# A change to a kernel

A Trainium2 kernel in raw Bass. Each change is traced through the code before it is run; then its result is given, and at the end why.

## The inputs

From the reference program:

~~~python
D_MODEL = 2048
BATCH = 1
SEQ = 256
DEPTH = 1
DEC_BATCH = 8
DEC_SEQ = 4
PAST_LEN = 256
PAGE_SIZE = 128
N_HEADS = 16
N_KV_HEADS = 4
GROUP = N_HEADS // N_KV_HEADS
HEAD_DIM = 64
CMP_STRIDE = 16
CMP_LEN = 2 * CMP_STRIDE
SEL_LEN = 64
N_SEL = 16
WINDOW = 512
Q_BLOCK = 128
FORCE_BONUS = 1e3
N_BUCKETS = 32
MAX_DISTANCE = 128
D_RNN = 1024
N_RNN_BLOCKS = 16
RNN_BLOCK = D_RNN // N_RNN_BLOCKS
CONV_WIDTH = 4
LRU_C = 8.0
D_FF = ((8 * D_MODEL + 3 * 256 - 1) // (3 * 256)) * 256
ALPHA = (2.0 * DEPTH) ** 0.25
BETA = (8.0 * DEPTH) ** -0.25
Q_W = N_HEADS * HEAD_DIM
KV_W = 2 * N_KV_HEADS * HEAD_DIM
IN_SPLITS = (Q_W, KV_W, KV_W, KV_W, 3 * N_HEADS, D_RNN, D_RNN, 2 * D_MODEL)
N_IN = Q_W + 3 * KV_W + 3 * N_HEADS + 2 * D_RNN + 2 * D_MODEL
kernel_name = 'nsa_rglru_hybrid_step'
~~~

The reference program's inputs, by name, type and shape:

~~~text
x_prompt: float32 [1, 256, 2048]
x_sample: float32 [8, 4, 2048]
c_prompt: float32 [1, 2048]
c_sample: float32 [8, 2048]
cache_cmp_kv: float32 [1, 20, 128, 2, 4, 64]
cache_slc_kv: float32 [1, 20, 128, 2, 4, 64]
cache_win_kv: float32 [1, 8, 256, 2, 4, 64]
state_conv: float32 [1, 8, 3, 1024]
state_rnn_h: float32 [1, 8, 1024]
page_table: int32 [8, 2]
rel_bias: float32 [32, 16]
w_ada: float32 [1, 2048, 12288]
b_ada: float32 [1, 12288]
w_in: float32 [1, 2048, 8752]
b_in: float32 [1, 8752]
cmp_pos: float32 [1, 2, 32, 64]
cmp_w1: float32 [1, 2, 32, 64, 64]
cmp_w2: float32 [1, 2, 64, 64]
w_attn_o: float32 [1, 1024, 2048]
conv_w: float32 [1, 4, 1024]
conv_b: float32 [1, 1024]
lru_wa: float32 [1, 16, 64, 64]
lru_ba: float32 [1, 1024]
lru_wi: float32 [1, 16, 64, 64]
lru_bi: float32 [1, 1024]
lru_lambda: float32 [1, 1024]
w_rnn_o: float32 [1, 1024, 2048]
w_out: float32 [1, 2048, 2048]
w_ffn_in: float32 [1, 2048, 11264]
w_ffn_out: float32 [1, 5632, 2048]
ln_g: float32 [1, 2, 2048]
ln_b: float32 [1, 2, 2048]
~~~

## The kernel

This version passes the check below. Parts that the changes do not touch are left out, as marked.

~~~python
from contextlib import ExitStack
import concourse.bass as bass
from concourse import mybir
F32 = mybir.dt.float32
F32R = mybir.dt.float32r
I32 = mybir.dt.int32
ACT = mybir.ActivationFunctionType
ALU = mybir.AluOpType
AX = mybir.AxisListType
P = 128
D = 2048
DC = D // P
TP, DEC_B, DEC_S = 256, 8, 4
TS = DEC_B * DEC_S
T = TP + TS
# ... lines 16 to 18 left out
H, KVH, HD = 16, 4, 64
NP_ = 8
PAST, PAGE = 256, 128
STRIDE, CMP = 16, 32
CHUNKS = PAST // STRIDE
NCMP = CHUNKS - 1
DR = 1024
RC = DR // P
# ... lines 27 to 35 left out
UNIT = DC * P
# ... lines 37 to 41 left out
RV = 512
BZ = 384
NADA = 6 * DC
class Stage:
    def __init__(self, pattern, n, r0, g0, a0=0):
        self.n, self.r0, self.g0, self.a0, self.U = n, r0, g0, a0, len(pattern)
        self.G = [p for p, c in enumerate(pattern) if c == "G"]
        self.A = [p for p, c in enumerate(pattern) if c == "A"]
        assert (n == 1 or self.U % RAW_SLOTS == 0) and len(self.G) % 2 == 0
        self.r_end, self.g_end, self.a_end = r0 + n * self.U, g0 + n * len(self.G), a0 + n * len(self.A)
    def raw(self, i, pos):
        k = i * (self.U // RAW_SLOTS) + (self.r0 + pos) // RAW_SLOTS
        return (self.r0 + pos) % RAW_SLOTS, k
    def rawG(self, i, j):
        n = len(self.G)
# ... lines 57 to 75 stand in the diff
FOUT[0] = Stage("GGGG", 8, FIN[0].r_end, FIN[0].g_end)
FIN[1] = Stage("GGGG", 11, FOUT[0].r_end, FOUT[0].g_end)
FOUT[1] = Stage("GGGG", 8, FIN[1].r_end, FIN[1].g_end)
G1, SH2, SC2, G2 = range(4)
assert NEXT.a_end == NADA
O_FIN = [FIRST.g0, FIN[0].g_end + 16]
O_NEXT, O_REST = NEXT.g0, FIN[0].g0
O_FOUT = [FIN[0].g_end, FIN[0].g_end + 16 + 2 * HALF]
class Chain:
    def __init__(self, eng, sem):
        self.eng, self.sem, self.n, self.i, self.per = eng, sem, 0, None, 0
# ... lines 87 to 91 left out
    def mark(self, ins):
        ins.then_inc(self.sem, 1)
# ... lines 94 to 98 left out
    def wait(self, value):
        self.eng.wait_ge(self.sem, value)
    def __call__(self, ins):
        self.wait(self.mark(ins))
def build(nc, a, out):
    with ExitStack() as ctx:
        def sem(name):
            return ctx.enter_context(nc.semaphore(name))
# ... lines 107 to 110 left out
        relrow = dram("relrow", [H * RV])
# ... lines 112 to 114 left out
        whi = [sbuf(ctx, f"whi{e}", [P, UNIT], F32R) for e in range(2)]
        wlo = [sbuf(ctx, f"wlo{e}", [P, UNIT], F32R) for e in range(2)]
# ... lines 117 to 128 left out
        bank = [ctx.enter_context(nc.psum_tensor(f"bank{b}", [P, 512], F32)) for b in range(8)]
        pz = ExitStack()
        ohr = sbuf(pz, "ohr", [33, 4 + RV])
        rel1 = sbuf(pz, "rel1", [33, H])
        selt = sbuf(pz, "selt", [33, DEC_S, P])
# ... lines 134 to 146 left out
        biasS = sbuf(s1, "biasS", [P, PAST + DEC_S])
        biasCS = sbuf(s1, "biasCS", [P, NCMP])
        late = sbuf(s1, "late", [P, 2 * NCMP + 2 * DC])
        maskC = late[:, 0:2 * NCMP].rearrange("p (q n) -> p q n", q=2)
        btanh = late[:, 2 * NCMP:2 * NCMP + 2 * DC]
# ... lines 152 to 154 left out
        ptab = sbuf(s1, "ptab", [1, 2 * DEC_B], I32)
# ... lines 156 to 158 left out
        xt = sbuf(p0, "xt", [P, DC, T])
        xm = sbuf(p0, "xm", [P, 2, 2, T])
        cond = sbuf(p0, "cond", [P, DC, NSEQ])
        rrow = sbuf(p0, "rrow", [H, RV])
# ... lines 163 to 178 left out
        gb = sbuf(p1, "gb", [6 * NP_, 1])
        wad = sbuf(p1, "wad", [P, 2, RC, HD])
        sp = sbuf(p1, "sp", [P, 6, RC])
        early = sbuf(p1, "early", [P, NP_ + 12 + 10 * RC + 4 * RC * DEC_B])
# ... lines 183 to 211 left out
        ohi = sbuf(p3, "ohi", [P, NP_, T], F32R)
        olo = sbuf(p3, "olo", [P, NP_, T], F32R)
# ... lines 214 to 239 left out
        raw_in = [sem(f"raw_in{s}") for s in range(RAW_SLOTS)]
        raw_used = [sem(f"raw_used{s}") for s in range(RAW_SLOTS)]
        hi_done = sem("hi_done")
        unit_done = sem("unit_done")
        acc_free = [sem("acc_free0"), sem("acc_free1")]
# ... lines 245 to 252 stand in the diff
        relrow_out = sem("relrow_out")
        mod_f, mod_hi, mod_lo = sem("mod_f"), sem("mod_hi"), sem("mod_lo")
        gate_t, gt_ok = sem("gate_t"), sem("gt_ok")
        g_out, g_in = sem("g_out"), sem("g_in")
        vt_mm, vt_ok = sem("vt_mm"), sem("vt_ok")
        rows_in, rows_cp, w1_in, cmp_mm, cmp_act = sem("rows_in"), sem("rows_cp"), [sem("w1k_in"), sem("w1v_in")], sem("cmp_mm"), sem("cmp_act")
        tail_cp, cmp_sum = sem("tail_cp"), sem("cmp_sum")
        w2_mm, kc_ok = sem("w2_mm"), sem("kc_ok")
        st_pre, st_conv = sem("st_pre"), sem("st_conv")
        conv_ok, rgate_mm, rg_act, q_ok, sq_ok, y_ok = (sem(n) for n in (
            "conv_ok", "rgate_mm", "rg_act", "q_ok", "sq_ok", "y_ok"))
        gy_ok, wc_ok = sem("gy_ok"), sem("wc_ok")
        bz_in, k_in, v_in, staged, scored, p_set = (sem(n) for n in (
            "bz_in", "k_in", "v_in", "staged", "scored", "p_set"))
        s_read, exped, p_ok, pt_mm, pt_act, pt_dve, pv_mm, o_ok = (sem(n) for n in (
            "s_read", "exped", "p_ok", "pt_mm", "pt_act", "pt_dve", "pv_mm", "o_ok"))
        mg_out, mgl_in = [sem("mg_out0"), sem("mg_out1")], [sem("mgl_in0"), sem("mgl_in1")]
        osp_hi, osp_lo, m_add, m_hi, m_ok = sem("osp_hi"), sem("osp_lo"), sem("m_add"), sem("m_hi"), sem("m_ok")
        z_ok, zs_add, ln_mean, ln_c, ln_sq, ln_var, ln_std, ln_n, ln_out = (sem(n) for n in (
            "z_ok", "zs_add", "ln_mean", "ln_c", "ln_sq", "ln_var", "ln_std", "ln_n", "ln_out"))
        ln_m0, sq_add, ln_d, ln_v, ln_r, ln_db, ln_rb = (sem(n) for n in (
            "ln_m0", "sq_add", "ln_d", "ln_v", "ln_r", "ln_db", "ln_rb"))
        z_pre, z_res, mod_p, ln_set, ln_bs, ln_pc, ln_pn = (sem(n) for n in (
            "z_pre", "z_res", "mod_p", "ln_set", "ln_bs", "ln_pc", "ln_pn"))
        h_hi, h_lo = sem("h_hi"), sem("h_lo")
        ln_last = sem("ln_last")
        stored, y_out = sem("stored"), sem("y_out")
        dve_c, pool_c, act_c = sem("dve_c"), sem("pool_c"), sem("act_c")
        def f32(ap):
            return ap.bitcast(F32)
        def split_hi(act, st_, i, j, size=UNIT):
            s, k = st_.rawG(i, j)
            e = (st_.g0 + j) % 2
            act.wait_ge(raw_in[s], k * 16 + 16)
            after(act, unit_done, st_.g(i, j) - 1)
            nc.scalar.copy(whi[e][:, 0:size], raw[:, s, 0:size]).then_inc(hi_done, 1)
        def split_lo(dve, st_, i, j, size=UNIT):
            s, k = st_.rawG(i, j)
            e = (st_.g0 + j) % 2
            dve.wait_ge(hi_done, st_.g(i, j) + 1)
            nc.vector.tensor_tensor(wlo[e][:, 0:size], raw[:, s, 0:size], f32(whi[e][:, 0:size]),
                                    ALU.subtract).then_inc(raw_used[s], 1)
# ... lines 295 to 298 left out
        def raw_of(n):
            if n < 16:
                return OUT.raw(n // 4, n % 4)
            return FIRST.raw(0, n - 16) if n < 20 else NEXT.raw(0, 0)
        last_user = {17: 12, 18: 13, 19: 14, 20: 15}
        def split_hi_n(act, n):
# ... lines 305 to 307 left out
            act.wait_ge(unit_done, OUT.g0 + user + 1)
# ... lines 309 to 323 left out
        def kv_written(eng):
            read_out(eng, KVS.g0, KVS.n - 1, 4, 3)
# ... lines 326 to 330 left out
        def grp(t, c0, n):
            return t[:, c0:c0 + n, TP:T].rearrange("p c (b s) -> p c b s", s=DEC_S)
        ORDER = (0, 1, 2, 6, 3, 4, 7, 5)
        def over(q):
            return z[:, 2 * q:2 * q + 2, :]
# ... lines 336 to 342 stand in the diff
        def _(sp):
            def load(st_, i, pos, first=False):
                s, k = st_.raw(i, pos)
                if not first:
                    sp.wait_ge(raw_used[s], k)
                if st_ in FOUT:
                    r = i * st_.U + (pos + st_.n * st_.U * FOUT.index(st_))
                    sp.dma_start(raw[:, s, 0:KUNIT], a["w_ffn_out_units"][r]).then_inc(raw_in[s], 16)
                else:
                    r0 = st_.r0 - (FOUT[0].n * FOUT[0].U if st_ is FIN[1] else 0)
                    r = i * st_.U + (r0 + pos)
                    sp.dma_start(raw[:, s], a["w_units"][r]).then_inc(raw_in[s], 16)
            sp.dma_start(cond[:], a["cond"]).then_inc(c_in, 16)
            for pos in range(INIT.U):
                if pos in INIT.A:
# ... lines 358 to 364 stand in the diff
            for st_ in (QS, KVS, RNN, MRG, CMB, OUT, FIRST, NEXT, FIN[0], FOUT[0], FIN[1], FOUT[1]):
                if st_.n == 1:
# ... lines 367 to 369 left out
                with sp.Fori(0, st_.n) as i:
                    for pos in range(st_.U):
                        load(st_, i, pos)
            for n, q in enumerate(ORDER):
                if n < 7:
                    sp.wait_ge(ln_out, 2 * n + 2)
                else:
                    sp.wait_ge(ln_out, 15)
                    sp.wait_ge(ln_last, 1)
                sp.dma_start(out["y"][:, 2 * q:2 * q + 2, :], z[:, 2 * q:2 * q + 2, :]).then_inc(y_out, 16)
            sp.wait_ge(y_out, 16 * 8)
            sp.wait_ge(stored, 16 * 3)
        @block.gpsimd
        def _(pool):
# ... lines 384 to 386 left out
            for n, (dst, v) in enumerate(((condp, 0.0), (selt, 0.0), (rel1[32:33, :], 1.0),
                           (w2b, 0.0), (wcur, 0.0), (ones, 1.0 / D), (epst, EPS), (gs, 0.0))):
                one(pool.memset(dst if isinstance(dst, bass.AP) else dst[:], v), pool_set, n + 1)
            pool.wait_ge(bias_ok, 1)
            pool.dma_start(relrow.rearrange("(h y) -> h y", h=H), rrow[:]).then_inc(relrow_out, 16)
            pool.wait_ge(relrow_out, 16)
            pool.wait_ge(mod_lo, 8)
            for h in range(2):
                half = slice(64 * h, 64 * h + 64)
                pool.dma_start(w2b[half, :, half], a["cmp_w2"].rearrange("k d e -> d k e")).then_inc(w_in_s, 16)
                for w, name in enumerate(("lru_wa", "lru_wi")):
                    pool.dma_start(wad[half, w],
                                   a[name].rearrange("(c a) d e -> a d c e", a=2)[h]).then_inc(w_in_s, 16)
# ... lines 400 to 414 left out
            pool.wait_ge(b_in, SMALL)
            pool.wait_ge(unit_done, QS.g0 + 2)
# ... lines 417 to 420 left out
            pool.tensor_copy(gTs[:].rearrange("c (s b) -> c s b", s=DEC_S),
                             gT[:, TP:T].rearrange("c (b s) -> c s b", s=DEC_S)).then_inc(pool_c, 1)
# ... lines 423 to 454 left out
            pool.wait_ge(w_in_s, 16 * 6)
# ... lines 456 to 470 left out
            def load_keys(t):
# ... lines 472 to 474 left out
                pool.dma_start(ks[:, 1, :, 0:PAST], a["win_k"][t]).then_inc(k_in, 16)
# ... lines 476 to 499 left out
            for n in range(2 * DC):
                read_out(pool, MRG.g0, n // 4, 4, n % 4)
# ... lines 502 to 522 left out
            pool.dma_start(z[:], a["x"]).then_inc(z_in, 16)
# ... lines 524 to 527 left out
            for n, q in enumerate((6, 7)):
# ... lines 529 to 531 left out
                if n == 0:
                    pool.wait_ge(ln_bs, 2)
                pool.wait_ge(ln_pc, n + 1)
# ... lines 535 to 557 stand in the diff
                    pe.wait_ge(raw_in[s], k * 16 + 16)
                    for q in range(4):
                        ins = pe.matmul(bank[6][32 * q:32 * q + 32, :], condp[:, 4 * q + u % 4, :],
                                        raw[:, s, q * 512:(q + 1) * 512], start=u % 4 == 0, stop=u % 4 == 3)
                    ins.then_inc(raw_used[s], 1)
            def a_turn(q):
                pe.wait_ge(ada_cp, q + 1)
                for e in range(4):
                    ins = pe.matmul(bank[6][:, 16 * e:16 * e + NSEQ], adp[:, e, :], selq[:], start=True, stop=True)
                ins.then_inc(ada_t, 1)
            def a_part(st_, i, u):
                s, k = st_.raw(i, st_.A[u])
                n = st_.a0 + i * len(st_.A) + u - INIT.a_end
                group, kc = n // DC, n % DC
                pe.wait_ge(raw_in[s], k * 16 + 16)
                if kc == 0:
                    pe.wait_ge(ada_cp, 8 + group - 1) if group > 1 else pe.wait_ge(ada_out, 8)
                for q in range(4):
# ... lines 576 to 587 stand in the diff
                pe.wait_ge(mod_lo, q + 1)
                s, k = INIT.rawG(0, q)
                pe.wait_ge(raw_used[s], k + 1)
                wt = (whi[q % 2], wlo[q % 2])
                for u in range(EARLY):
                    for c in range(2):
# ... lines 594 to 630 stand in the diff
            ins.then_inc(gate_t, 1)
            kv_written(pe)
            for br in range(2):
# ... lines 634 to 642 left out
            def compress(kv):
                pe.wait_ge(w1_in[kv], 16)
                pe.wait_ge(w_in_s, 16 * 6)
# ... lines 646 to 650 left out
                after(pe, rg_act, (RNN.n - 1) * 2 * kv)
                rows = cmp_rows[:].rearrange("p r (k l n) -> p (r k) l n", k=2, l=STRIDE)
                for l in range(STRIDE):
                    for tap in range(2):
                        for h in range(2):
                            half = slice(64 * h, 64 * h + 64)
                            to = half if tap == 0 else slice(64 - 64 * h, 128 - 64 * h)
# ... lines 658 to 660 left out
            def compress_out(kv):
# ... lines 662 to 664 left out
                else:
                    for g2 in range(2):
                        cols_ = slice(g2 * P, (g2 + 1) * P)
# ... lines 668 to 670 left out
                            ins = pe.matmul(bank[4][64 * h:64 * h + NCMP, cols_], hv[:, g2, DEC_B, :], w2b[:, 1, :],
                                            start=True, stop=True)
                    ins.then_inc(w2_mm, 1)
# ... lines 674 to 680 stand in the diff
                        compress(kv)
                    if kv is not None and j == 1:
                        compress_out(kv)
# ... lines 684 to 693 left out
            for i in range(1, RNN.n - 1):
                recurrent(i)
            recurrent(RNN.n - 1, 1)
            pe.wait_ge(kc_ok, 3)
            def score(t):
                g2 = t // 4
                halves = [(h, slice(64 * h, 64 * h + 64)) for h in range(2)]
                for h, half in halves:
                    pe.matmul(bank[4 + h][:, 0:TP], qT[half, t, 0:P], kvT[half, 1:3, g2, 0:P], start=True, stop=True)
                for qt in range(2):
                    c0 = TP + NCMP * qt
                    for h, half in halves:
                        ins = pe.matmul(bank[4 + h][:, c0:c0 + NCMP], qT[half, t, qt * P:(qt + 1) * P], kcT[half, g2, DEC_B, :],
# ... lines 707 to 714 left out
                for br in range(2):
                    for g in range(KVH):
# ... lines 717 to 740 left out
            def weigh(t):
# ... lines 742 to 759 left out
                for g_ in range(2):
                    pair = [(g, bank[7][64 * (g % 2):64 * (g % 2) + 64, g_ * 16:g_ * 16 + 16], slice(64 * g, 64 * g + 64))
# ... lines 762 to 771 left out
            for n in range(2 * DC):
                b = (MRG.g0 + n) % 2
                pe.wait_ge(acc_free[b], (MRG.g0 + n) // 2)
                g_unit(MRG, n // 4, n % 4, DC, [(b, 0, *X, 0, True, True)])
                if n == 0:
                    group_turn(SH2)
                if n == 1:
                    pe.wait_ge(ada_out, 8 + SH2 + 1)
# ... lines 780 to 785 left out
            def merge(i):
                for j in range(4):
                    b = (CMB.g0 + j) % 2
                    pe.wait_ge(acc_free[b], i * 2 + (CMB.g0 + j) // 2)
                    ready = None
                    if i == 0 and j == 0:
                        def ready(kk):
# ... lines 793 to 799 stand in the diff
                pe.wait_ge(zs_add, 14 * n + 8)
                pe.matmul(bank[2][:, 0:T], ones[:], zsum[:], start=True, stop=True).then_inc(ln_mean, 1)
            def out_unit(n, ready=None):
# ... lines 803 to 806 left out
                three(w_of(n), DC, [(b, 0, *X, 0, True, True)], ready).then_inc(unit_done, 1)
            for n in range(16):
                out_unit(n, (lambda kk: pe.wait_ge(m_ok, kk + 1)) if n == 0 else None)
# ... lines 810 to 840 left out
            norm(0, lambda m: [a_part(FIRST, 0, u) for u in ((0,) if m == 0 else (1, 2, 3))])
            last = (FIRST.g0 + 3) % 2
# ... lines 843 to 846 left out
            pe.wait_ge(acc_free[last], (FIRST.g0 + 1 - last) // 2)
            for kk in range(DC):
                if kk % 2 == 0:
                    pe.wait_ge(mod_lo, 8 + kk // 2 + 1)
                for u in range(4):
                    ins = step(bank[first_bank[u]][:, 0:T], w_of(16 + u), slice(kk * P, (kk + 1) * P), X, kk,
                               kk == 0, kk == DC - 1)
                    if kk == DC - 1:
                        ins.then_inc(unit_done, 1)
            for i in range(NEXT.n):
                for j in range(4):
# ... lines 858 to 860 left out
                    if i == 0 and j == 0:
                        s, k = raw_of(20)
                        pe.wait_ge(raw_used[s], k + 1)
# ... lines 864 to 870 stand in the diff
                    for j in range(4):
                        b = (o0 + j) % 2
                        pe.wait_ge(acc_free[b], i * 2 + (o0 + j) // 2)
                        g_unit(FIN[half], i, j, DC, [(b, 0, *X, 0, True, True)])
# ... lines 875 to 877 left out
                def fout(i):
                    for j in range(4):
# ... lines 880 to 884 left out
                        g_unit(FOUT[half], i, j, KS, [(b, 0, hhi, hlo, KS * (j % 2), j % 2 == 0, j % 2 == 1)])
# ... lines 886 to 894 left out
                    with pe.Fori(5, FOUT[1].n) as i:
                        fout(i)
# ... lines 897 to 908 stand in the diff
                after(act, ada_t, i * (len(st_.A) // 4) + (st_.a0 // 4 + m))
                act.wait_ge(raw_used[s], k + 1)
# ... lines 911 to 915 left out
                nc.scalar.copy(adp[:].rearrange("p e n -> p (e n)"), bank[6 + group % 2][:]).then_inc(ada_cp, 1)
            def mod_high(n, tm, q, slot):
# ... lines 918 to 925 stand in the diff
                    nc.scalar.activation(sp[:, 1, :], sp[:, 0, :], ACT.Exp, scale=-1.0).then_inc(act_set, 1)
            split_hi(act, QS, 0, 0)
            for j in range(2):
                split_hi(act, QS, 0, j + 1)
                if j == 0:
                    act.wait_ge(unit_done, QS.g0 + 1)
                    nc.scalar.activation(gT[:], bank[0][0:48, 0:T], ACT.Sigmoid, bias=gb[:]).then_inc(acc_free[0], 1)
            with act.Fori(0, KVS.n) as i:
                for j in range(4):
                    split_hi(act, KVS, i, j + 1)
            group_copy(KVS, G1)
            def compress_act(kv):
# ... lines 938 to 943 left out
                dst = hk[:] if kv == 0 else hv[:].rearrange("p g s n -> p (g s n)")
                nc.scalar.activation(dst, hsum[:, 0:n], ACT.Silu, bias=hsum[:, n:n + 1]).then_inc(cmp_act, 1)
            def compress_copy(kv):
# ... lines 947 to 950 left out
                else:
                    nc.scalar.copy(vcs[:], bank[5][0:DEC_B * NCMP, 0:256])
                    for h in range(2):
                        rows = slice(64 * h, 64 * h + NCMP)
                        ins = nc.scalar.copy(vcp[rows, :], bank[4][rows, 0:256])
                    ins.then_inc(kc_ok, 1)
            act.wait_ge(dve_set, 3)
            def recurrent(i, kv=None):
                for j in range(4):
# ... lines 960 to 970 left out
                    if j % 2:
                        act.wait_ge(unit_done, RNN.g(i, j) + 1)
# ... lines 973 to 986 left out
                        nc.scalar.activation(av[:, 0:L], rg[:, 0:L], ACT.Exp, scale=sp[:, 5, bass.ds(c, 1)],
                                             bias=sp[:, 5, bass.ds(c, 1)]).then_inc(gy_ok, 1)
# ... lines 989 to 995 left out
            def merge_gate(n):
                b = (MRG.g0 + n) % 2
                act.wait_ge(unit_done, MRG.g0 + n + 1)
                after(act, mg_out[n % 2], 16 * (n // 2))
                nc.scalar.activation(mg[:, n % 2], bank[b][:, 0:T], ACT.Tanh, scale=0.5,
                                     bias=btanh[:, n:n + 1]).then_inc(acc_free[b], 1)
# ... lines 1002 to 1024 left out
            for n in range(2 * DC):
# ... lines 1026 to 1032 left out
                if n == 2 * DC - 1:
                    act.wait_ge(o_ok, 16)
                    for dst, src in ((ohi, qT), (yhi, yv)):
                        for q in range(4):
                            nc.scalar.copy(dst[:, 2 * q:2 * q + 2, :], src[:, 2 * q:2 * q + 2, :]).then_inc(osp_hi, 1)
            merge_gate(2 * DC - 1)
            with act.Fori(0, CMB.n) as i:
# ... lines 1040 to 1044 left out
                act.wait_ge(z_in, 16)
# ... lines 1046 to 1048 left out
            def squares(n, c):
                z0, c0, a0 = 32 * n, 8 * n, 7 * n
                def square(dst, c, size=2):
                    return nc.scalar.activation(dst, z[:, c:c + size, :], ACT.Square).then_inc(ln_sq, 1)
# ... lines 1053 to 1055 left out
                elif c == 10:
                    act.wait_ge(ln_c, c0 + 2)
                    square(sqsum[:], 0)
                    act.wait_ge(ln_c, c0 + 3)
                    square(sq[:, 0], 2)
                elif c == 11:
                    act.wait_ge(z_ok, z0 + 10)
                    square(sq[:, 1], 8)
                    act.wait_ge(ln_c, c0 + 5)
                    act.wait_ge(sq_add, a0 + 1)
                    square(sq[:, 0], 4)
                elif c == 12:
                    act.wait_ge(ln_c, c0 + 6)
# ... lines 1069 to 1106 left out
            for j in range(4):
                act.wait_ge(unit_done, FIRST.g0 + 4)
# ... lines 1109 to 1114 left out
            def fin_act(st_, o0, c0, i, last):
                for j in range(4):
# ... lines 1117 to 1119 left out
                    act.wait_ge(unit_done, st_.g(i, j) + 1)
# ... lines 1121 to 1130 left out
            for half in range(2):
                def fin(i, last):
                    fin_act(FIN[half], (O_REST, O_FIN[1])[half], (8, HALF)[half], i, last)
                def fout(i, last):
                    for j in range(4):
                        if last and j == 3:
                            if half == 0:
                                split_hi(act, FOUT[half], i, j + 1, UNIT)
                        else:
                            split_hi(act, FOUT[half], i, j + 1, KUNIT)
# ... lines 1141 to 1166 left out
                    nc.scalar.activation(z[:, c, :], z[:, c, :], ACT.Identity, scale=lnp[:, 1, 0, c:c + 1],
                                         bias=lnp[:, 1, 1, c:c + 1]).then_inc(ln_out, 1)
        @block.vector
# ... lines 1170 to 1175 stand in the diff
            gate1 = bada[:, 2 * DC:3 * DC]
            v.tensor_scalar(gate1, gate1, 1.0, None, ALU.add)
            rest = bada[:, 4 * DC:6 * DC]
            ch(v.tensor_scalar(rest, rest, 1.0, None, ALU.add))
            def a_out(q):
                dve.wait_ge(ada_t, q + 1)
                v.tensor_tensor(ada[:, bass.ds(q * 4, 4), :], bank[6][:, 0:64].rearrange("p (e s) -> p e s", e=4)[:, :, 0:NSEQ],
                                bc(bada[:, bass.ds(q * 4, 4)], NSEQ), ALU.add).then_inc(ada_out, 1)
            def group_out(group):
                dve.wait_ge(ada_t, 8 + group + 1)
                first = (2 + group) * DC
                v.tensor_tensor(ada[:, first:first + DC, :].rearrange("p (q e) s -> p e q s", e=4),
                                bank[4][:].rearrange("p (e q s) -> p e q s", e=4, q=4)[:, :, :, 0:NSEQ],
                                bc(bada[:, first:first + DC].rearrange("p (q e) -> p e q", e=4), NSEQ),
                                ALU.add).then_inc(ada_out, 1)
            def mod_full(n, src, tm, q, slot):
# ... lines 1192 to 1198 left out
                cols_ = src[:, bass.ds(q * 2, 2), TP:T].rearrange("p c (b s) -> p c b s", s=DEC_S)
                ch(v.tensor_tensor(new, cols_, bc(ada[:, bass.ds(scale, 2), 1:NSEQ], DEC_S), ALU.mult))
                v.tensor_tensor(new, new, bc(ada[:, bass.ds(shift, 2), 1:NSEQ], DEC_S), ALU.add).then_inc(mod_f, 1)
# ... lines 1202 to 1206 left out
            def softplus():
                lam = lrup[:, 3, :]
                ch(v.tensor_scalar(sp[:, 1, :], lam, -1.0, None, ALU.mult))
                v.tensor_tensor(sp[:, 0, :], lam, sp[:, 1, :], ALU.max).then_inc(dve_set, 1)
                dve.wait_ge(act_set, 1)
                e_, z_, z2, s_ = sp[:, 1, :], sp[:, 2, :], sp[:, 3, :], sp[:, 4, :]
# ... lines 1213 to 1219 left out
                ch(v.scalar_tensor_tensor(s_, s_, 1.0, z_, ALU.add, ALU.mult))
                ch(v.tensor_scalar(e_, lam, -1.0, 0.0, ALU.mult, ALU.max))
                ch(v.scalar_tensor_tensor(s_, s_, 2.0, e_, ALU.mult, ALU.add))
# ... lines 1223 to 1249 stand in the diff
            for u in range(EARLY):
                ins = v.tensor_scalar(qT[:, u, :], bank[EARLY_BANK[u]][:, 0:T], qb[:, u:u + 1], SCALE, ALU.add, ALU.mult)
                if u < 2:
                    ins.then_inc(acc_free[u], INIT.g_end // 2)
            for j in range(2):
                split_lo(dve, QS, 0, j + 1)
            dve.wait_ge(unit_done, QS.g0 + 2)
            v.tensor_scalar(qT[:, EARLY, :], bank[1][:, 0:T], qb[:, EARLY:EARLY + 1], SCALE, ALU.add, ALU.mult).then_inc(acc_free[1], 1)
            with dve.Fori(0, KVS.n) as i:
                for j in range(4):
                    b = (KVS.g0 + j) % 2
                    split_lo(dve, KVS, i, j + 1)
                    dve.wait_ge(unit_done, KVS.g(i, j) + 1)
# ... lines 1263 to 1270 left out
            def chain_rnn(c):
# ... lines 1272 to 1284 left out
                v.tensor_tensor(yv[:, bass.ds(c, 1), TP:T].squeeze(1).rearrange("p (b s) -> p b s", s=DEC_S), starts(th, 4),
                                gy[:, TP:T].rearrange("p (b s) -> p b s", s=DEC_S), ALU.mult).then_inc(y_ok, 1)
            def compress_sum(kv):
# ... lines 1288 to 1290 left out
                late = tail[:].rearrange("p (r n) -> p r n", n=CHUNKS)
                v.tensor_tensor(hsum[:].rearrange("p (r n) -> p r n", n=NCMP), lead[:, :, 0:NCMP], late[:, :, 1:CHUNKS],
                                ALU.add).then_inc(cmp_sum, 1)
            def recurrent(i, before=True, kv=None):
                for j in range(4):
# ... lines 1296 to 1303 left out
                    if j % 2 == 0:
                        b = (RNN.g0 + j) % 2
                        dve.wait_ge(unit_done, RNN.g(i, j) + 1)
# ... lines 1307 to 1334 left out
            def weighed(t):
# ... lines 1336 to 1338 left out
                v.tensor_copy(qT[:, :, t * DEC_S + TP:(t + 1) * DEC_S + TP],
                              bank[7][:, 0:32].rearrange("p (c s) -> p c s", s=DEC_S)).then_inc(o_ok, 2)
            pc4 = pcs[:, :, 0:NCMP].rearrange("p (q h) n -> p q h n", q=2)
            def scored_first(t):
# ... lines 1343 to 1346 left out
                for h in range(2):
                    for q in range(2):
                        x0 = CMP - 1 + P * (1 - q)
                        c0 = TP + NCMP * q
# ... lines 1351 to 1424 left out
            with dve.Fori(0, CMB.n) as i:
                for j in range(4):
# ... lines 1427 to 1429 left out
                    dve.wait_ge(unit_done, CMB.g(i, j) + 1)
# ... lines 1431 to 1440 left out
            def gated(o0, i, per, j, g, z0):
# ... lines 1442 to 1445 left out
                v.tensor_tensor(zt[:].rearrange("p (b s) -> p b s", s=DEC_S),
                                bank[b][:, TP:T].rearrange("p (b s) -> p b s", s=DEC_S),
                                bc(ada[:, bass.ds(n + g, 1), 1:NSEQ].squeeze(1), DEC_S), ALU.mult).then_inc(acc_free[b], 1)
# ... lines 1449 to 1454 left out
            def shifted(n, c):
                c0, a0, s0 = 8 * n, 7 * n, 9 * n
# ... lines 1457 to 1462 left out
                if c == 9:
# ... lines 1464 to 1466 left out
                    dve.wait_ge(ln_c, c0 + 3)
                elif c == 10:
                    for q in (5, 2, 3):
                        center(q)
                    dve.wait_ge(ln_c, c0 + 6)
                elif c == 11:
# ... lines 1473 to 1475 left out
                    dve.wait_ge(ln_c, c0 + 8)
# ... lines 1477 to 1497 left out
            for c in range(16):
# ... lines 1499 to 1502 left out
                if c == 2:
                    dve.wait_ge(ada_out, 8 + SC2 + 1)
# ... lines 1505 to 1510 left out
                dve.wait_ge(unit_done, OUT.g0 + c + 1)
# ... lines 1512 to 1532 left out
            def mod_sample(q):
# ... lines 1534 to 1539 left out
                v.tensor_tensor(new, new, bc(ada[:, 3 * DC + 2 * q:3 * DC + 2 * q + 2, 1:NSEQ], DEC_S), ALU.add).then_inc(mod_f, 1)
# ... lines 1541 to 1560 left out
            dve.wait_ge(unit_done, FIRST.g0 + 4)
            for j in (1, 3):
                fin_dve(bank[3 if j == 1 else (FIRST.g0 + 3) % 2], FIRST.g0, 0, 0, j)
            with dve.Fori(0, NEXT.n) as i:
                for j in range(4):
                    split_lo(dve, NEXT, i, j + 1)
                    if j % 2:
                        dve.wait_ge(unit_done, NEXT.g(i, j) + 1)
                        fin_dve(bank[(O_NEXT + j) % 2], O_NEXT, 2, i, j)
            ch(v.memset(zsum[:], 0.0))
            for half in range(2):
                def fin(i, last):
                    o0 = (O_REST, O_FIN[1])[half]
                    for j in range(4):
                        split_lo(dve, FIN[half], i, j + 1, KUNIT if last and j == 3 else UNIT)
                        if j % 2:
                            dve.wait_ge(unit_done, FIN[half].g(i, j) + 1)
                            fin_dve(bank[(o0 + j) % 2], o0, (8, HALF)[half], i, j)
                def fout(i, last):
                    for j in range(4):
# ... lines 1581 to 1585 left out
                        if j % 2:
                            late = half == 1 and isinstance(i, int)
                            if late:
                                shifted(1, 2 * i + j // 2)
                            dve.wait_ge(unit_done, FOUT[half].g(i, j) + 1)
# ... lines 1591 to 1598 left out
                if half == 0:
                    group_out(G2)
                    dve.wait_ge(ada_out, 8 + G2 + 1)
# ... lines 1602 to 1700 left out
    ins = {
        "w_units": units, "w_ffn_out_units": fo, "x": feat(x), "cond": feat(c),
        "keep": flat(cols(b_ada[0])[:, ada_order], selq,
                     np.stack([np.stack([cols(ln_g[0][n]), cols(ln_b[0][n])], 1) for n in range(2)], 1),
                     np.eye(P, dtype=np.float32)),
        "ohr": one_hot(259 - np.arange(4 + RV)), "rel": rel_bias[:, heads.reshape(-1)],
# ... lines 1707 to 1724 left out
    ins, n_phys = lay_out(**{k: np.asarray(v) for k, v in inputs.items()})
# ... lines 1726 to 1742 left out
~~~

## The check

Each version is built for the chip and then run in the instruction-level simulator with its race detector on. The run must end, and the outputs must be finite and agree with the reference within bounds. A version can fail by a data race, a semaphore race, a deadlock, NaN or inf, wrong values, a read of memory that it has not written, or a refusal by the build. The simulator fills memory that was never written with NaN and refuses most reads of bytes that still belong to an earlier tile.

## Change 1, to the kernel above

~~~diff
--- before.py
+++ after.py
@@ -57,19 +57,19 @@
         return self.raw(i, self.U * (j // n) + self.G[j % n])
     def g(self, i, j):
         return i * len(self.G) + (self.g0 + j)
-INIT = Stage("AAAAG" * 8, 1, 0, 0, 0)
+INIT = Stage("AAAAG" * 7 + "GAAAA", 1, 0, 0, 0)
 EARLY = 7
 QS = Stage("GAAGAA", 1, INIT.r_end, INIT.g_end, INIT.a_end)
-KVS = Stage("GAGAGAGA", 3, QS.r_end, QS.g_end, QS.a_end)
-RNN = Stage("GAGAGAGA", 4, KVS.r_end, KVS.g_end, KVS.a_end)
+KVS = Stage("GGAAGGAA", 3, QS.r_end, QS.g_end, QS.a_end)
+RNN = Stage("GGAAGGAA", 4, KVS.r_end, KVS.g_end, KVS.a_end)
 MRG = Stage("GGGG", 8, RNN.r_end, RNN.g_end)
 SCORE = (2, 5, 9, 12, 16, 19, 23, 26)
 TURN = tuple(n + 2 for n in SCORE)
 WEIGH = tuple(n + 3 for n in SCORE)
-CMB = Stage("GAGAGAGA", 4, MRG.r_end, MRG.g_end, RNN.a_end)
+CMB = Stage("GGAAGGAA", 4, MRG.r_end, MRG.g_end, RNN.a_end)
 OUT = Stage("GGGG", 4, CMB.r_end, CMB.g_end)
 FIRST = Stage("GGGGAAAA", 1, OUT.r_end, OUT.g_end, CMB.a_end)
-NEXT = Stage("GAGAGAGA", 3, FIRST.r_end, FIRST.g_end, FIRST.a_end)
+NEXT = Stage("GGAAGGAA", 3, FIRST.r_end, FIRST.g_end, FIRST.a_end)
 FIN = [None, None]
 FOUT = [None, None]
 FIN[0] = Stage("GGGG", 7, NEXT.r_end, NEXT.g_end)
@@ -245,8 +245,8 @@
         ada_cp = sem("ada_cp")
         ada_t = sem("ada_t")
         ada_out = sem("ada_out")
-        c_in, x_in, w_in_s, z_in = sem("c_in"), sem("x_in"), sem("w_in_s"), sem("z_in")
-        a_in, b_in = sem("a_in"), sem("b_in")
+        c_in, x_in, w_in_s, z_in = sem("c_in"), [sem("x_in0"), sem("x_in1")], sem("w_in_s"), sem("z_in")
+        a_in, b_in, t_in = sem("a_in"), sem("b_in"), sem("t_in")
         pool_set, dve_set, act_set = sem("pool_set"), sem("dve_set"), sem("act_set")
         early_ok = sem("early_ok")
         cond_ok, bias_mm, bias_ok = sem("cond_ok"), sem("bias_mm"), sem("bias_ok")
@@ -336,7 +336,7 @@
         def both(t):
             return t.unsqueeze(1).broadcast_to([P, 2, T])
         block = ctx.enter_context(nc.Block())
-        SMALL = 16 * 6
+        SMALL = 16 * 4
         N_POOL = 8
         EARLY_BANK = (0, 1, 2, 3, 4, 5, 7)
         @block.sync
@@ -358,7 +358,7 @@
                     load(INIT, 0, pos, first=pos < RAW_SLOTS)
                 else:
                     q = pos // 5
-                    sp.dma_start(xt[:, 2 * q:2 * q + 2, :], a["x"][:, 2 * q:2 * q + 2, :]).then_inc(x_in, 16)
+                    sp.dma_start(xt[:, 2 * q:2 * q + 2, :], a["x"][:, 2 * q:2 * q + 2, :]).then_inc(x_in[q % 2], 16)
                     s, k = INIT.raw(0, pos)
                     sp.wait_ge(raw_used[s], k)
                     sp.dma_start(raw[:, s, 0:EARLY * 2 * P], a["w_units"][pos][:, 0:EARLY * 2 * P]).then_inc(raw_in[s], 16)
@@ -535,23 +535,23 @@
                 pool.tensor_tensor(over(q), over(q), both(rstd[:]), ALU.mult).then_inc(ln_pn, 1)
         @block.tensor
         def _(pe):
-            def g_unit(st_, i, j, kin, parts, ready=None):
+            def g_unit(st_, i, j, kin, parts, ready=None, m=P):
                 s, k = st_.rawG(i, j)
                 e = (st_.g0 + j) % 2
                 pe.wait_ge(raw_used[s], k + 1)
-                three((whi[e], wlo[e]), kin, parts, ready).then_inc(unit_done, 1)
+                three((whi[e], wlo[e]), kin, parts, ready, m).then_inc(unit_done, 1)
             def step(acc, wt, w, x, c, start, stop):
                 pe.matmul(acc, wt[1][:, w], x[0][:, c, :], start=start, stop=False)
                 pe.matmul(acc, wt[0][:, w], x[1][:, c, :], start=False, stop=False)
                 return pe.matmul(acc, wt[0][:, w], x[0][:, c, :], start=False, stop=stop)
-            def three(wt, kin, parts, ready=None):
+            def three(wt, kin, parts, ready=None, m=P):
                 for b, k0, mh, ml, c0, start, stop in parts:
                     for kk in range(kin):
                         if ready:
                             ready(k0 + kk)
-                        w = slice((k0 + kk) * P, (k0 + kk + 1) * P)
-                        m = step(bank[b][:, 0:T], wt, w, (mh, ml), c0 + kk, start and kk == 0, stop and kk == kin - 1)
-                return m
+                        w = slice((k0 + kk) * P, (k0 + kk) * P + m)
+                        ins = step(bank[b][0:m, 0:T], wt, w, (mh, ml), c0 + kk, start and kk == 0, stop and kk == kin - 1)
+                return ins
             def a_units(st_, i, us):
                 for u in us:
                     s, k = st_.raw(i, st_.A[u])
@@ -576,12 +576,19 @@
                     ins = pe.matmul(bank[6 + group % 2][32 * q:32 * q + 32, :], condp[:, kc, :],
                                     raw[:, s, q * 512:(q + 1) * 512], start=kc == 0, stop=kc == DC - 1)
                 ins.then_inc(raw_used[s], 1)
+            def a_parts(st_, i, u):
+                if u % 2:
+                    a_part(st_, i, u - 1)
+                    a_part(st_, i, u)
             def group_turn(group):
                 pe.wait_ge(ada_cp, 8 + group + 1)
                 pe.wait_ge(ada_out, 8 + group)
                 for e in range(4):
                     ins = pe.transpose(bank[4][:, e * P:(e + 1) * P], adp[:, e, :], ident[:])
                 ins.then_inc(ada_t, 1)
+            pe.wait_ge(t_in, 32)
+            pe.wait_ge(pool_set, 3)
+            pe.matmul(bank[5][0:H, 0:RV], rel1[:], ohr[:, 4:4 + RV], start=True, stop=True)
             pe.wait_ge(cond_ok, 1)
             X = (xhi, xlo)
             def early_unit(q):
@@ -594,37 +601,46 @@
                         n = (c * EARLY + u) * P
                         ins = step(bank[EARLY_BANK[u]][:, 0:T], wt, slice(n, n + P), X, 2 * q + c, q + c == 0, q + c == 8)
                 ins.then_inc(unit_done, 1)
-            for q in range(8):
-                pe.wait_ge(ada_out, q) if q else pe.wait_ge(a_in, 16)
-                a_units(INIT, 0, range(4 * q, 4 * q + 4))
-                a_turn(q)
-                if q == 0:
-                    pe.wait_ge(pool_set, N_POOL)
-                    pe.wait_ge(dve_set, 1)
-                    pe.matmul(bank[5][0:H, 0:RV], rel1[:], ohr[:, 4:4 + RV], start=True, stop=True)
-                    for s in range(DEC_S):
-                        pe.matmul(bank[2][:, 0:PAST + DEC_S], selt[:, s, :], ohr[:, 3 - s:3 - s + PAST + DEC_S],
-                                  start=s == 0, stop=s == 3)
+            def table(u):
+                if u == 2:
                     for s in range(DEC_S):
                         ins = pe.matmul(bank[3][:, 0:NCMP], selt[:, s, :],
                                         ohr[:, 34 - s:34 - s + STRIDE * NCMP:STRIDE], start=s == 0, stop=s == 3)
                     ins.then_inc(bias_mm, 1)
+                    return
+                for s in (2 * u, 2 * u + 1):
+                    pe.matmul(bank[2][:, 0:PAST + DEC_S], selt[:, s, :], ohr[:, 3 - s:3 - s + PAST + DEC_S],
+                              start=s == 0, stop=s == 3)
+            for q in range(8):
+                if q:
+                    pe.wait_ge(ada_out, q)
+                    a_units(INIT, 0, range(4 * q, 4 * q + 4))
+                else:
+                    for u in range(4):
+                        a_units(INIT, 0, (u,))
+                        if u == 0:
+                            pe.wait_ge(dve_set, 1)
+                        if u < 3:
+                            table(u)
+                    pe.wait_ge(a_in, 16)
+                a_turn(q)
+                if q == 1:
                     pe.wait_ge(bias_ok, 1)
-                else:
+                if q:
                     early_unit(q - 1)
             early_unit(7)
-            def plain(st_, i, j, ready=None):
+            def plain(st_, i, j, ready=None, m=P):
                 b = (st_.g0 + j) % 2
                 after(pe, acc_free[b], i * (len(st_.G) // 2) + (st_.g0 + j) // 2)
-                g_unit(st_, i, j, DC, [(b, 0, *X, 0, True, True)], ready)
+                g_unit(st_, i, j, DC, [(b, 0, *X, 0, True, True)], ready, m)
             for j in range(2):
-                plain(QS, 0, j)
+                plain(QS, 0, j, m=6 * NP_ if j == 0 else P)
                 for u in (2 * j, 2 * j + 1):
                     a_part(QS, 0, u)
             for i in range(KVS.n):
                 for j in range(4):
                     plain(KVS, i, j)
-                    a_part(KVS, i, j)
+                    a_parts(KVS, i, j)
             read_out(pe, QS.g0, 0, 2, 0)
             for tt in range(2):
                 ins = pe.transpose(bank[5][:, tt * 48:tt * 48 + 48], gT[:, tt * P:(tt + 1) * P], ident[0:48, 0:48])
@@ -674,7 +690,7 @@
             def recurrent(i, kv=None):
                 for j in range(4):
                     plain(RNN, i, j)
-                    a_part(RNN, i, j)
+                    a_parts(RNN, i, j)
                     if i == 0 and j == 1:
                         group_turn(G1)
                     if kv is not None and j == 0:
@@ -793,7 +809,7 @@
                             if kk % 2 == 0:
                                 pe.wait_ge(osp_lo, kk // 2 + 1)
                     g_unit(CMB, i, j, RC, [(b, 0, ohi, olo, 0, True, True), (2 + b, RC, yhi, ylo, 0, True, True)], ready)
-                    a_part(CMB, i, j)
+                    a_parts(CMB, i, j)
             for i in range(CMB.n):
                 merge(i)
             def shift_mean(n):
@@ -864,7 +880,7 @@
                         three(w_of(20), DC, [(b, 0, *X, 0, True, True)]).then_inc(unit_done, 1)
                     else:
                         g_unit(NEXT, i, j, DC, [(b, 0, *X, 0, True, True)])
-                    a_part(NEXT, i, j)
+                    a_parts(NEXT, i, j)
             for half in range(2):
                 st_, o0 = FIN[half], (O_REST, O_FIN[1])[half]
                 def fin(i):
@@ -897,12 +913,13 @@
             norm(1, lambda m: None)
         @block.scalar
         def _(act):
+            act.dma_start(rel1[0:32, :], a["rel"]).then_inc(t_in, 16)
+            act.dma_start(ohr[:], a["ohr"]).then_inc(t_in, 16)
             act.dma_start(keep[:], a["keep"]).then_inc(a_in, 16)
             act.wait_ge(c_in, 16)
             act.wait_ge(pool_set, 1)
             nc.scalar.activation(condp[:, :, 0:NSEQ], cond[:], ACT.Silu).then_inc(cond_ok, 1)
-            for dst, name in ((ohr[:], "ohr"), (rel1[0:32, :], "rel"), (early[:], "early"), (late[:], "late"), (gb[:], "b_gate"),
-                              (ptab[:], "page_table")):
+            for dst, name in ((early[:], "early"), (late[:], "late"), (gb[:], "b_gate"), (ptab[:], "page_table")):
                 act.dma_start(dst, a[name]).then_inc(b_in, 16)
             def a_copy(st_, i, m):
                 s, k = st_.raw(i, st_.A[4 * m + 3])
@@ -918,8 +935,11 @@
                 act.wait_ge(mod_f, q + (8 * n + 1))
                 nc.scalar.copy(xhi[:, bass.ds(q * 2, 2), :], tm[:, slot]).then_inc(mod_hi, 1)
             for q in range(8):
+                if q == 7:
+                    split_hi(act, INIT, 0, q, EARLY * 2 * P)
                 a_copy(INIT, 0, q)
-                split_hi(act, INIT, 0, q, EARLY * 2 * P)
+                if q < 7:
+                    split_hi(act, INIT, 0, q, EARLY * 2 * P)
                 mod_high(0, xm, q, q % 2)
                 if q == 1:
                     act.wait_ge(dve_set, 2)
@@ -1170,6 +1190,13 @@
         def _(dve):
             ch = Chain(dve, dve_c)
             v = nc.vector
+            dve.wait_ge(t_in, 32)
+            dve.wait_ge(pool_set, 3)
+            for s in range(DEC_S):
+                for h in range(2):
+                    ins = v.tensor_copy(selt[:, s, :].rearrange("k (g m) -> k g m", m=32)[:, h:KVH:2, s:16:DEC_S],
+                                        rel1[:].rearrange("k (g r h) -> k g r h", g=2, h=2)[:, :, :, h])
+            ins.then_inc(dve_set, 1)
             dve.wait_ge(a_in, 16)
             scales = bada[:, 0:2 * DC].rearrange("p (m k) -> p m k", k=4)[:, :, 2:4]
             v.tensor_scalar(scales, scales, 1.0, None, ALU.add)
@@ -1223,27 +1250,23 @@
                 ch(v.tensor_scalar(sp[:, 5, :], s_, -0.5 * LRU_C, None, ALU.mult))
                 ch(v.tensor_scalar(lrup[:, 1:3, :], lrup[:, 1:3, :], 0.5, None, ALU.mult))
                 v.tensor_scalar(s_, s_, 0.5 * LRU_C, None, ALU.mult).then_inc(dve_set, 1)
-            dve.wait_ge(b_in, SMALL)
-            dve.wait_ge(pool_set, N_POOL)
-            for s in range(DEC_S):
-                for h in range(2):
-                    ins = v.tensor_copy(selt[:, s, :].rearrange("k (g m) -> k g m", m=32)[:, h:KVH:2, s:16:DEC_S],
-                                        rel1[:].rearrange("k (g r h) -> k g r h", g=2, h=2)[:, :, :, h])
-            ins.then_inc(dve_set, 1)
-            v.tensor_scalar(btanh[:], btanh[:], 0.5, None, ALU.mult)
+            dve.wait_ge(bias_mm, 1)
+            v.tensor_copy(rrow[:], bank[5][0:H, 0:RV][:, ::-1])
+            v.tensor_copy(biasS[:], bank[2][:, 0:PAST + DEC_S])
+            v.tensor_copy(biasCS[:], bank[3][:, 0:NCMP]).then_inc(bias_ok, 1)
             for q in range(8):
+                if q == 7:
+                    split_lo(dve, INIT, 0, q, EARLY * 2 * P)
                 a_out(q)
-                dve.wait_ge(x_in, 16 * (q + 1))
+                dve.wait_ge(x_in[q % 2], 16 * (q // 2 + 1))
                 dve.wait_ge(ada_out, q + 1)
                 mod_full(0, xt, xm, q, q % 2)
-                if q == 0:
-                    dve.wait_ge(bias_mm, 1)
-                    v.tensor_copy(rrow[:], bank[5][0:H, 0:RV][:, ::-1])
-                    v.tensor_copy(biasS[:], bank[2][:, 0:PAST + DEC_S])
-                    v.tensor_copy(biasCS[:], bank[3][:, 0:NCMP]).then_inc(bias_ok, 1)
-                split_lo(dve, INIT, 0, q, EARLY * 2 * P)
+                if q < 7:
+                    split_lo(dve, INIT, 0, q, EARLY * 2 * P)
                 mod_low(0, xm, q, q % 2)
                 if q == 1:
+                    dve.wait_ge(b_in, SMALL)
+                    v.tensor_scalar(btanh[:], btanh[:], 0.5, None, ALU.mult)
                     softplus()
             split_lo(dve, QS, 0, 0)
             dve.wait_ge(unit_done, INIT.g_end)
~~~

### Trace

1. Hunks in order. Patterns: INIT ends "GAAAA"; KVS, RNN, CMB, NEXT become "GGAAGGAA". Semaphores: `x_in` becomes a pair, `t_in` is new. `SMALL` goes from 96 to 64. The x load increments `x_in[q % 2]`. PE: `m` is added to `g_unit`, `three`, `plain`; `a_parts` is added; the bank 5 matmul moves to the front; the bank 2 and 3 table matmuls interleave with ada units 0 to 2; QS unit 0 uses m=48. ACT: `rel1` and `ohr` DMAs come first on `t_in`; at q=7 `split_hi` precedes `a_copy`. DVE: `selt` copies come first on `t_in` and `pool_set` 3; the bias copies precede the q loop; `split_lo` leads at q=7; `b_in` is awaited at q=1.

2. Ring geometry. The assert requires U % RAW_SLOTS == 0 for stages with U=4, so RAW_SLOTS divides 4; its line is left out and 4 is taken. INIT has A at 0-3, 5-8, ..., 30-33, 36-39 and G at 4, 9, ..., 34, 35. The counts stay 32 and 8, so every `r_end`, `g_end`, `a_end` is unchanged. For the last G, `q = pos // 5` = 35 // 5 = 7, which is right. `rawG(0, 7)` gives pos 35: slot 3, k=8.

3. Does q=7 deadlock? The load of pos 39 (slot 3, k=9) waits `raw_used[3]` >= 9. Uses 3, 7, ..., 31 are eight PE increments and the ninth is `split_lo` of pos 35. A[31] is pos 39, so `a_copy(7)` waits `raw_used[3]` >= 10, and `a_out(7)` waits `ada_t`. With the split left after `a_out(7)` that would be a cycle. The new code has DVE run `split_lo(..., q)` first; it needs `hi_done` 8. ACT also splits first; it needs raw pos 35 and `unit_done` 6, that is early units 0 to 5. PE completes `early_unit(5)` inside its q=6 trip, which needs `mod_lo` 6 and nothing from q=7. Pos 35 loads after pos 31 is consumed, also at PE q=6. The chain is acyclic.

4. Is `whi[1]`/`wlo[1]` overwritten early? Unit 7 uses e=1, last read by unit 5. `after(act, unit_done, st_.g(i, j) - 1)` asks for 6, which covers unit 5. `wlo` follows through `hi_done`. `early_unit(6)` reads e=0. `early_unit(7)` waits `raw_used[3]` >= 9, the DVE increment; the tenth is ordered after it by the load of pos 39, so the wait has no ambiguous source.

5. Trips 0 and 3 are unchanged in the q<7 form: `a_copy(0)` waits pos 3 (slot 3, k=0, value 1), and `split` 0 uses pos 4 (slot 0, k=1). At q=3, pos 18 ends the A group and pos 19 is G, slot 3, k=4.

6. Can x loads share a semaphore in flight? x6 is issued at pos 34 and x7 at pos 35, nearly together, on different semaphores. For x7 against x5: before pos 35, SP issues pos 33, which waits for use of pos 29, the `split_lo(5)` on DVE. That follows `dve.wait_ge(x_in[1], 48)`. For x2 against x0: pos 13 waits use of pos 9, `split_lo(1)`, after x0's wait. For x6 against x4: pos 33 again follows x4's wait. The values 16*(q//2+1) are 16, 16, 32, 32, ..., 64, 64, four increments on each. Neither semaphore has two DMAs outstanding, so the hazard the Trainium skill's DMA page describes, intermediate counts filled by a later transfer, does not arise.

7. Front of PE. `rel1[0:32, :]` and `ohr` are written by two DMAs, and `t_in` 32 is the total of both. Row 32 is memset n=2, so `pool_set` 3. PE and DVE both wait both. `selt` memset is n=1, inside 3. DVE fills `selt`, its last copy giving `dve_set` 1; PE waits `dve_set` 1 after ada unit 0 and before `table(0)`. `dve_set` values 2 and 3 still come from `softplus`.

8. Table accumulation. Bank 2: s=0 start, s=1, then s=2, s=3 stop over u=0 and 1. Bank 3: four at u=2, then `bias_mm`. Between them only bank 6 is written, so no `start` clears another open group. TensorE matmuls complete in program order by the Trainium skill's TensorE page, so the one increment covers banks 5, 2 and 3.

9. Do the bias copies stall anything? DVE waits `bias_mm` before q=0; PE reaches it with `t_in` 32, `pool_set` 3, `cond_ok`, raw data and `dve_set` 1 only. PE's later writes to banks 2, 3 and 5 by `early_unit(0)` follow `pe.wait_ge(bias_ok, 1)` at q=1. Meanwhile PE and ACT touch bank 6 only. No collision and no cycle.

10. Moved waits. `selq` is first read in `a_turn(0)`, after `pe.wait_ge(a_in, 16)`; `condp` is covered by `cond_ok`. `btanh`, in `late`, is scaled after `b_in` 64: four DMAs, early, late, gb, ptab. `softplus` reads `lrup` after the same wait. ACT's `dve_set` 2 at q=1 comes after its own q=1 `mod_high`. DVE reaches `softplus` after `mod_low(1)`, which needs only that.

11. Removed waits on `pool_set` 8: these covered `w2b`, `wcur`, `ones`, `epst` and `gs`. PE's `compress` waits `w_in_s`, whose DMAs Pool issues after the memsets; the body of `one` is left out. `ones` is read in the norms, after that. The first readers or writers of `wcur` and `gs` are left out, so that edge stays unproved, with no printed line showing a break.

12. m=48. `w` takes columns kk*128 to kk*128+48 and the output is `bank[0][0:48, 0:T]`. ACT reads exactly `bank[0][0:48, 0:T]`. The next user of bank 0 starts with `start=True` over 128 partitions, so bits left on partitions 48 to 63 do no harm. In `three` the old local `m` is renamed `ins`, and the return follows it.

13. Paired stages. KVS r0=46: G0 slot 2, G1 slot 3, A0 slot 0, A1 slot 1, G2 slot 2. PE consumes G0, G1, A0, A1, the load order. Does the look-ahead split hang? G2 needs G0's `split_lo`, plus the loads of A0 and A1, which need rings 44 and 45, consumed in QS after its unit 1. Middle trip i=1: A0 waits A2 of i=0, used after `plain(KVS, 0, 3)`. Last trip j=3: RNN G0 waits G2's split and loads of A2 and A3, which need A0 and A1 used at j=1. All lie behind completed work.

14. `rawG(i, 4)` is U + G[0] = 8, the next trip's G0 or, in the last trip, the next stage's G0, for KVS, RNN, CMB and NEXT alike. `raw_of(20)` is `NEXT.raw(0, 0)`, still G.

15. Does the A delay upset group ends? `a_parts` runs at u=1 and 3, so kc stays 0..15 in order in each group, with `start` at kc=0. The last A is pos 7 as before. RNN `group_turn(G1)` waits `ada_cp` 9, from KVS's copy. `compress` at j=0 now precedes A0; A2's load depends on A0, and DVE's splits of G1 and G2 do not.

16. Host packing of `w_units` is left out; whether it follows `Stage` is not shown, and its neighbours index by pattern everywhere on the device.

17. Weighing: no fault is found on the printed lines. The riskiest new access is raw slot 3 at pos 35 and 39 in trip 7, closed by `split_lo(dve, INIT, 0, q, EARLY * 2 * P)` ahead of `a_out(q)`. The residual risk is the dropped `pool_set` 8 wait and the unseen host packing. The forecast is that the version passes.

Verdict before the run: it passes the check (chance of passing: 83 in 100).

### Result

The version passed the check.

## Why change 1 passed

A near version failed with a semaphore race:

~~~text
SemaphoreRace: DVE (I-12804) waits for semaphore $116 x_in >= 112, which can be met by SP (I-123) (incremented it to 112) and also by SP (I-126) (incremented it to 128): on hardware the wait may pass after either.
~~~

From that version to this one:

~~~diff
--- before.py
+++ after.py
@@ -246,5 +246,5 @@
         ada_t = sem("ada_t")
         ada_out = sem("ada_out")
-        c_in, x_in, w_in_s, z_in = sem("c_in"), sem("x_in"), sem("w_in_s"), sem("z_in")
+        c_in, x_in, w_in_s, z_in = sem("c_in"), [sem("x_in0"), sem("x_in1")], sem("w_in_s"), sem("z_in")
         a_in, b_in, t_in = sem("a_in"), sem("b_in"), sem("t_in")
         pool_set, dve_set, act_set = sem("pool_set"), sem("dve_set"), sem("act_set")
@@ -359,5 +359,5 @@
                 else:
                     q = pos // 5
-                    sp.dma_start(xt[:, 2 * q:2 * q + 2, :], a["x"][:, 2 * q:2 * q + 2, :]).then_inc(x_in, 16)
+                    sp.dma_start(xt[:, 2 * q:2 * q + 2, :], a["x"][:, 2 * q:2 * q + 2, :]).then_inc(x_in[q % 2], 16)
                     s, k = INIT.raw(0, pos)
                     sp.wait_ge(raw_used[s], k)
@@ -1259,5 +1259,5 @@
                     split_lo(dve, INIT, 0, q, EARLY * 2 * P)
                 a_out(q)
-                dve.wait_ge(x_in, 16 * (q + 1))
+                dve.wait_ge(x_in[q % 2], 16 * (q // 2 + 1))
                 dve.wait_ge(ada_out, q + 1)
                 mod_full(0, xt, xm, q, q % 2)
~~~

The place most easily broken is the end of INIT. The pattern "AAAAG" * 7 + "GAAAA" puts the last two "G" entries at positions 34 and 35, so between the x loads for q=6 and q=7 SP waits only for `raw_used[2]` >= 8, which is PE's use of position 30 in trip 6, and not for anything behind DVE's wait for x load 6. With one semaphore both DMAs can be in flight. The near version's message says so: DVE's wait for `x_in` >= 112, which is 16 * 7 for q=6, can be met by I-123 (to 112) or by I-126 (to 128). The Trainium skill's DMA page gives the chip side: engines finish independently, so a later DMA's increments can fill an earlier count, and `xt` chunks 12 and 13 could be read before they land.

The lines that prevent it are `.then_inc(x_in[q % 2], 16)` and `dve.wait_ge(x_in[q % 2], 16 * (q // 2 + 1))`. Loads 6 and 7 now use different semaphores. Load 7 shares with load 5, but SP reaches it only after the load of position 33 waits for use of position 29, which is `split_lo` of q=5, behind DVE's wait for x load 5. The single semaphore was protected in the passing kernel by its pattern: position 39 followed position 38, whose slot is freed by the split of position 34, behind DVE's wait for load 6.

The trace in hindsight. The forecast was right. Step 6 decided it: loads 6 and 7 are nearly together but on different semaphores, and 7 is ordered behind DVE's wait for 5. Step 3 rightly clears the ring at q=7, where the tenth use of slot 3 is behind the split of position 35.

Step 3 is false in "eight PE increments": position 19 is a G, as step 5 says, so its use of slot 3 is counted by `split_lo` of q=3 on DVE, and the eight uses are seven by PE and one by DVE. The count and the conclusion stand.

RAW_SLOTS = 4 in step 2 is a guess from an unprinted line. Steps 11 and 16 rested on left-out lines; the pass settles both for the simulator only.

To carry over. When a load order is changed so that two DMAs on one semaphore are issued closer together, check for each intermediate wait that the next DMA on that semaphore is issued only after that wait has passed, or after the increments that the wait counts have arrived.
